# A change to a kernel

A Trainium2 kernel in raw Bass. Each change is traced through the code before it is run; then its result is given, and at the end why.

## The inputs

From the reference program:

~~~python
D_MODEL = 1024
BATCH = 1
SEQ = 256
DEPTH = 2
BLOCK = 128
HEAD_DIM = 64
N_HEADS_FOX = 16
N_HEADS_DIL = 16
WIDTH_FOX = N_HEADS_FOX * HEAD_DIM
WIDTH_DIL = N_HEADS_DIL * HEAD_DIM
DIL_PATTERNS = ((128, 1), (512, 4), (2048, 16))
N_HEADS_RET = 4
RET_QK_DIM = 256
RET_V_DIM = 512
RET_CHUNK = 128
ROT_BASE = 10000.0
EPS = 1e-6
NEG = -1e30
N_EVEN = (DEPTH + 1) // 2
N_ODD = DEPTH // 2
EVEN_IN = 4 * WIDTH_FOX + N_HEADS_FOX + 4 * WIDTH_DIL
EVEN_MIX = WIDTH_FOX + WIDTH_DIL
ODD_IN = 2 * N_HEADS_RET * RET_QK_DIM + 2 * N_HEADS_RET * RET_V_DIM
ODD_MIX = N_HEADS_RET * RET_V_DIM
f32 = jnp.float32
N_HEADS = 8
N_KV = 2
HPG = N_HEADS // N_KV
ATTN_W = N_HEADS * HEAD_DIM
KV_W = N_KV * HEAD_DIM
CONV_CH = D_MODEL - ATTN_W
CONV_W = 3
D_MIX = ATTN_W + CONV_CH
CMP_BLOCK = 32
CMP_STRIDE = 16
CMP_HIDDEN = 256
SEL_BLOCK = 64
SEL_TOPN = 16
WINDOW = 512
WIN_QBLOCK = 128
SEL_QCHUNK = 64
D_FF = 2816
N_EXPERTS = 8
TOP_K = 2
D_FF_EXPERT = 1408
N_DENSE = (DEPTH + 1) // 2
def setup_inputs(seed=0):
    out = dict(first_inputs(seed))
    for name, value in second_inputs(seed + 1).items():
        if name != "x":
            out[name + "_2"] = value
    return out
def setup_inputs(seed=0):
    import zlib
    import numpy as np
    out = dict(_drawn_inputs(seed))
    spreads = {}
    factors = {'even_norm': 4.29, 'cmp_pos_2': 4.638, 'cmp_b1_2': 8.0, 'cmp_b2_2': 8.0, 'odd_norm': 8.0}
    for name, (base, spread) in spreads.items():
        noise = np.random.default_rng([zlib.crc32(name.encode()), seed]).standard_normal(out[name].shape)
        drawn = base * np.exp(spread * noise) if base else spread * noise
        out[name] = jnp.asarray(drawn.astype(out[name].dtype))
    for name, factor in factors.items():
        out[name] = (out[name] * factor).astype(out[name].dtype)
    return out
~~~

## The kernel

This version passes the check below. Parts that the changes do not touch are left out, as marked.

~~~python
from contextlib import ExitStack
import numpy as np
import concourse.bass as bass
from concourse import mybir
P = 128
S = 256
NT = S // P
D = 1024
KD = D // P
SLOT = 2048
RING = 3
HD = 64
# ... lines 13 to 19 left out
FT = 22
NE = 8
PAIRS = NE // 2
NSMALL = 16 + 2 * 24 + NE
NEG = -1e30
SCALE = HD ** -0.5
ALPHA = (2 * DEPTH) ** 0.25
EPS, LN_EPS = 1e-6, 1e-5
F32 = mybir.dt.float32
F32R = mybir.dt.float32r
ALU = mybir.AluOpType
ACT = mybir.ActivationFunctionType
AX = mybir.AxisListType
EV_V, EV_G = (8, 20), (24, 28)
EV_OUT = 32
OD_QK, OD_V, OD_G, OD_OUT = 40, 48, 56, 64
L_IN = (72, 124)
I_KC, I_U, I_W1, I_C, I_B = 4, 5, 7, 11, 13
L_WO = (87, 139)
# ... lines 39 to 44 stand in the diff
C_ROW = C_CMP + 2 * NCMP
C_RANK = C_ROW + 2
C_IOTA = C_RANK + NE
N_CONST = C_IOTA + P
E_DIL = 0
E_CUM = E_DIL + 384
O_RET = 0
O_COS = O_RET + RH * 384
O_SIN = O_COS + S
N_EXTRA = O_SIN + S
V_EVEN, V_ODD = 0, 8
V_LN = 16
V_BF = V_LN + 4 * 16
V_POS = V_BF + 16
V_B1 = V_POS + 64
V_B2K = V_B1 + 8
V_B2V = V_B2K + 2
V_CONV = V_B2V + 128
N_VEC = V_CONV + 24
def shape_constants():
# ... lines 65 to 73 left out
    count = sum(((dist >= 0) & (dist % r == 0) & (dist <= w)).astype(np.float64)
                for w, r in ((128, 1), (512, 4), (2048, 16)))
    even[:, E_DIL:E_DIL + 384] = np.where(count > 0, np.log(np.maximum(count, 1)) / SCALE, NEG)
# ... lines 77 to 88 left out
    inv = (1.0 / (10000.0 ** np.linspace(0.0, 1.0, P))).astype(np.float32)
    ang = inv[:, None] * np.arange(S, dtype=np.float32)[None, :]
    odd[:, O_COS:O_COS + S] = np.cos(ang.astype(np.float64))
    odd[:, O_SIN:O_SIN + S] = np.sin(ang.astype(np.float64))
    c[:, C_RANK:C_RANK + NE] = NE - np.arange(NE)
    c[:, C_IOTA:C_IOTA + P] = np.arange(P)
    return c, np.stack([even, odd])
class Ticks:
    def __init__(self, eng, sem):
        self.eng, self.sem, self.n = eng, sem, 0
    def __call__(self, ins):
        ins.then_inc(self.sem, 1)
        self.n += 1
    def sync(self):
        self.eng.wait_ge(self.sem, self.n)
def build(nc, a, out):
    ctx = ExitStack()
    with ctx:
        def sb(name, shape, dt=F32):
# ... lines 108 to 114 stand in the diff
        y_at = nc.sbuf_base
        y_hi, y_lo = sb("y_hi", [P, FT, S], F32R), sb("y_lo", [P, FT, S], F32R)
        y_spare = [nc.alloc_sbuf_tensor_at(f"y_spare{j}", [P, FT, S], F32, offset=y_at + 4 * FT * S * j) for j in range(2)]
        x = sb("x", [P, NT, D])
        const = sb("const", [P, N_CONST])
        vec = sb("vec", [P, N_VEC])
        small_hi, small_lo = sb("small_hi", [P, KD, NSMALL], F32R), sb("small_lo", [P, KD, NSMALL], F32R)
        arena = sb("arena", [P, 8192])
        prob = sb("prob", [P, 2 * AHEAD, 384])
        over = sb("over", [P, 2, NT, P])
        probT = sb("probT", [P, 2, 384])
        stat = sb("stat", [P, 2 * AHEAD, 6])
        tiny = sb("tiny", [P, 256])
        part = sb("part", [P, 2, 512])
        extra = sb("extra", [P, N_EXTRA])
        def view(at, shape):
            n = int(np.prod(shape))
            names = " ".join("abc"[:len(shape)])
            return arena[:, at:at + n].rearrange(f"p ({names}) -> p {names}", **dict(zip("abc", shape)))
# ... lines 134 to 151 left out
        xc_hi, xc_lo = (t[:, 8:12, :].rearrange("p a b -> p (a b)")[:, 0:960]
                        .rearrange("p (a b c) -> p a b c", a=2, b=16) for t in (y_hi, y_lo))
        hid = extra[:, 0:120].rearrange("p (a b c) -> p a b c", a=2, b=2)
        kc2 = extra[:, 120:150]
        hid_rows = extra[0:2 * NCMP, 512:1024]
        vc2 = extra[0:NCMP, 160:288].rearrange("p (a b) -> p a b", a=2)
        gates = extra[:, 288:336].rearrange("p (a b) -> p a b", a=NT)
        c8 = part[:, 0, 0:S]
        g_ps = [ctx.enter_context(nc.psum_tensor(f"g_ps{j}", [P, 512], F32)) for j in range(3)]
        a_ps = [ctx.enter_context(nc.psum_tensor(f"a_ps{j}", [P, 512], F32)) for j in range(4)]
        o_ps = ctx.enter_context(nc.psum_tensor("o_ps", [P, 512], F32))
        zero_col = sb("zero_col", [P, 1])
        logits = extra[0:NE, 512:512 + S]
        f_acc = view(0, (NT, D))
        o_sb = view(2048, (2, D))
        upto = view(6144, (NT, S))
        sel = view(6656, (NT, 2, P))
        sel_g = view(7168, (NT, 2, P))
        back = view(7680, (2, S))
        ranks = extra[:, 336:400].rearrange("p (a b c) -> p a b c", a=2, b=NT)
        ranks_now = extra[:, 400:408].rearrange("p (a b c) -> p a b c", a=2, b=NT)
        loops = sb("loops", [1, 1], mybir.dt.int32)
        def gate_view(s):
            flat = prob[:, :, :].rearrange("p a b -> p (a b)")
            return flat[:, (s % 3) * 512:(s % 3 + 1) * 512]
        oyT = view(0, (16, S))
# ... lines 178 to 184 stand in the diff
        const_in, vec_in, small_in, x_in = sem("const_in"), sem("vec_in"), sem("small_in"), sem("x_in")
        extra_in, rows_in, w2_in, final_in = sem("extra_in"), sem("rows_in"), sem("w2_in"), sem("final_in")
        small_hi_done, small_done = sem("small_hi_done"), sem("small_done")
        act_own, dve_own, pool_own = sem("act_own"), sem("dve_own"), sem("pool_own")
        n_z, root_in, root_done = sem("n_z"), sem("root_in"), sem("root_done")
        n_tr, n_ev, n_hi, n_lo, h_done = sem("n_tr"), sem("n_ev"), sem("n_hi"), sem("n_lo"), sem("h_done")
        narrow_full = sem("narrow_full")
        f_in, f_exp, f_ln, f_log, f_cum, f_c8 = (sem("f_" + n) for n in ("in", "exp", "ln", "log", "cum", "c8"))
        sc_full, mx_done, ex_done, over_done = (sem(n) for n in ("sc_full", "mx_done", "ex_done", "over_done"))
        tr_done, pv_done, o_free = (sem(n) for n in ("tr_done", "pv_done", "o_free"))
        pt_done = [sem("pt_even"), sem("pt_odd")]
        gate_done, y_made, y_split = sem("gate_done"), sem("y_made"), sem("y_split")
        r_sc, r_dec, r_out, r_norm, r_tr, r_hi, r_lo = (
            sem("r_" + n) for n in ("sc", "dec", "out", "norm", "tr", "hi", "lo"))
        r_y, r_ev = sem("r_y"), sem("r_ev")
        z_pad, xc_made, xc_hi_done, xc_split = sem("z_pad"), sem("xc_made"), sem("xc_hi_done"), sem("xc_split")
        hid_copied, hid_turned, kv_full, kc_done, gates_done = (
            sem(n) for n in ("hid_copied", "hid_turned", "kv_full", "kc_done", "gates_done"))
        m_logits, m_copied = sem("m_logits"), sem("m_copied")
        m_d, m_exp, m_on, m_rank, upto_in, m_loops = (sem("m_" + n) for n in ("d", "exp", "on", "rank", "upto_in", "loops"))
        m_now, m_sel, m_x, m_xhi, m_xlo = (sem("m_" + n) for n in ("now", "sel", "x", "xhi", "xlo"))
        m_tr, m_back, m_ytr, m_yhi, m_y, m_osb, m_sct, m_acc = (
            sem("m_" + n) for n in ("tr", "back", "ytr", "yhi", "y", "osb", "sct", "acc"))
        out_done = sem("out_done")
        g_slots = [s for a0, n in ([(0, 32), (40, 24), (91, 22)]
                                   + [(L_IN[l] + c, n) for l in range(DEPTH) for c, n in ((0, 7), (I_W1, 1), (I_W1 + 3, 1), (I_C, 4))]
                                   + [(MOE + 33 * i, 22) for i in range(PAIRS)]) for s in range(a0, a0 + n)]
        g_nth = {s: sum(1 for r in g_slots if r < s and r % 3 == s % 3) for s in g_slots}
        A_L = (16, 28)
        Y_L, Y_FFN = (8, 8 + 6 + FT), 8 + 6
# ... lines 215 to 241 left out
                                         first=br in (0, 2), last=br in (1, 2),
                                         k_ready=(kc_done, l + 1) if c else None,
                                         v_ready=(g_free[j], nth + 1) if c else None))
            return jobs
        def spans(jb):
            return ((0, NCMP), (NCMP, NCMP)) if jb["mask"] == "cmp" else ((0, P), (P, S))
        pair_g = [sum(1 for m in range(FT) if (MOE + m) % 3 == j) for j in range(3)]
        def loops_of(eng):
            eng.wait_ge(m_loops, 1)
            return eng.value_load(loops[0:1, 0:1], min_val=PAIRS - 1, max_val=2 * PAIRS - 1)
        T_BANK = (o_ps, a_ps[3])
        G_AFTER = ((0,), (1,), (2, 3), (4,))
        L_STEPS = {0: (4,), 1: (5,), 2: (6,), 3: (7, 8), 4: (9, 10), 5: (11,), 6: (12,), 8: (13,), 9: (14,)}
        STEP_ROWS, STEP_TURN, STEP_KV = 4, 5, 6
        GATHER = (1, 3, 5, 7)
        block = ctx.enter_context(nc.Block())
        from_x, from_y = (x_hi, x_lo), (y_hi, y_lo)
        @block.sync
        def _(sp):
# ... lines 261 to 280 stand in the diff
        @block.gpsimd
        def _(pool):
            own = Ticks(pool, pool_own)
            pool.dma_start(small_raw, a["small"]).then_inc(small_in, 16)
            pool.dma_start(extra[:, :], a["extra"][0]).then_inc(extra_in, 16)
            own(pool.memset(zero_col[:, :], 0.0))
            own(pool.memset(tiny[:, 226:228], -0.5))
            own.sync()
            pool.memset(c8, 0.0).then_inc(z_pad, 1)
            roots = []
            def root():
                roots.append(0)
                pool.wait_ge(root_in, len(roots))
                pool.tensor_tensor(tiny[:, 228:230], tiny[:, 224:226], tiny[:, 226:228], ALU.pow).then_inc(root_done, 1)
            def split_x(i):
                for b in range(4):
                    pool.wait_ge(n_hi, 4 * i + b + 1)
                    pool.tensor_tensor(x_lo[:, 2 * b:2 * b + 2, :], xT[:, 2 * b:2 * b + 2, :],
                                       x_hi[:, 2 * b:2 * b + 2, :].bitcast(F32), ALU.subtract).then_inc(n_lo, 1)
            def split_y(made, count, src, at, n, turn=0):
                pool.wait_ge(made, count)
                own(pool.tensor_tensor(y_hi[:, at:at + n, :], src,
                                       zero_col[:, 0:1].unsqueeze(2).to_broadcast([P, n, S]), ALU.add))
                pool.wait_ge(pool_own, own.n + FT * turn)
# ... lines 305 to 310 left out
            def token_h(i, tiles=range(NT)):
# ... lines 312 to 316 left out
                for t in tiles:
                    ins = pool.tensor_tensor(x[:, t, :], x[:, t, :], row[:, 1, :], ALU.add)
# ... lines 319 to 343 left out
            for l in range(DEPTH):
# ... lines 345 to 363 left out
                if l == 0:
                    for m in range(FT):
# ... lines 366 to 378 left out
        def _(pe):
# ... lines 380 to 390 left out
            def weights(s, shape):
                kw = dict(zip("kc", shape))
                return pick((w_hi[s % RING], w_lo[s % RING]), lambda t: t[:, :].rearrange("p (k c) -> p k c", **kw))
            coming = []
            def rows_slot(s):
                pe.wait_ge(lo_done, s + 1)
# ... lines 397 to 413 left out
            def token_slot(s):
                pe.wait_ge(lo_done, s + 1)
# ... lines 416 to 418 left out
            def out_slot(s0, halves, n):
                s, c, h = s0 + n, n % 4, n // 4
                pe.wait_ge(lo_done, s + 1)
# ... lines 422 to 445 left out
            def attention(jobs, a0, outs_read, between):
                def scores(i, jb):
# ... lines 448 to 452 left out
                    for t, (at, keys) in enumerate(spans(jb)):
                        for h in range(2):
                            mm = mm32(a_ps[h][:, at:at + keys], jb["q"][h][:, t * P:(t + 1) * P],
                                      jb["k"][h][:, 0:keys], stop=jb["fox"] is None)
                        if jb["fox"] is not None:
# ... lines 458 to 463 left out
                def turn(i, jb):
# ... lines 465 to 493 left out
                for i in range(len(jobs) + 3):
                    if i < len(jobs):
                        scores(i, jobs[i])
                    if 2 <= i < len(jobs) + 2:
                        turn(i - 2, jobs[i - 2])
# ... lines 499 to 591 left out
            def feed_forward(s0):
                for m in range(FT):
                    rows_slot(s0 + m)
                for c in range(FT // 2):
                    s = s0 + FT + c
                    pe.wait_ge(lo_done, s + 1)
                    pe.wait_ge(y_split, Y_FFN + 2 * c + 2)
                    w = weights(s, (2, D))
                    for k in range(2):
                        for t in range(NT):
                            for n in range(2):
                                mm = parts_mm(a_ps[2 * t + n][:, :],
                                              pick(from_y, lambda u: u[:, 2 * c + k, t * P:(t + 1) * P]),
                                              pick(w, lambda u: u[:, k, n * 512:(n + 1) * 512]), c == 0 and k == 0,
                                              c == FT // 2 - 1 and k == 1)
                    mm.then_inc(used, 1)
            transposed_norm(2)
            for l in range(DEPTH):
# ... lines 610 to 616 left out
                def compress(kind, h):
# ... lines 618 to 621 left out
                    pe.wait_ge(lo_done, s + 1)
# ... lines 623 to 699 left out
            def experts(i, last):
# ... lines 701 to 705 left out
                def turn_hidden(c):
                    if c == 0:
                        pe.wait_ge(m_acc, 1 + 4 * i)
                    if c >= 2:
                        pe.wait_ge(m_y, c - 1 + FT // 2 * i)
                    for m in (2 * c, 2 * c + 1):
                        j = (MOE + m) % 3
                        pe.wait_ge(g_free[j], g_nth[MOE + m] + 1 + pair_g[j] * i)
                        tr = turned(a_ps[2 + c % 2][:, (m % 2) * P:(m % 2 + 1) * P], hidden_at(m))
                    tr.then_inc(m_ytr, 1)
                for m in range(FT):
                    s, e = MOE + m, m // 11
                    pe.wait_ge(lo_done, s + 1 + 33 * i)
# ... lines 719 to 726 left out
                for c in range(FT // 2):
                    s = MOE + FT + c
                    pe.wait_ge(lo_done, s + 1 + 33 * i)
                    pe.wait_ge(m_y, c + 1 + FT // 2 * i)
# ... lines 731 to 737 left out
                    if c == 0:
                        turn_hidden(FT // 2 - 1)
# ... lines 740 to 744 left out
                        else:
                            pe.wait_ge(m_xlo, 4 + q + 4 * i)
                        gather(q, o_ps)
                pe.wait_ge(m_back, 1 + i)
                pe.wait_ge(m_osb, 4 + 4 * i)
                for t in range(NT):
                    for n in range(2):
                        for e in range(2):
                            mm = mm32(a_ps[2 * t + n][:, :], back[:, e, t * P:(t + 1) * P],
                                      o_sb[:, e, n * 512:(n + 1) * 512], e == 0, e == 1)
                mm.then_inc(m_sct, 1)
            before = loops_of(pe)
            with pe.Fori(0, before) as i:
                experts(i, False)
            experts(before, True)
        @block.scalar
        def _(act):
            own = Ticks(act, act_own)
# ... lines 763 to 774 stand in the diff
                act.activation(dst, src, ACT.Copy).then_inc(g_free[s % 3], 1)
                ahead(s)
            def hi_x(i):
                for b in range(4):
                    act.wait_ge(n_ev, 4 * i + b + 1)
                    act.activation(x_hi[:, 2 * b:2 * b + 2, :], xT[:, 2 * b:2 * b + 2, :], ACT.Copy).then_inc(n_hi, 1)
            def attention(jobs, a0, between):
                def exps(i, h):
                    n, slot = 2 * (a0 + i) + h, 2 * ((a0 + i) % AHEAD) + h
                    act.wait_ge(mx_done, n + 1)
                    for t, (at, keys) in enumerate(spans(jobs[i])):
                        pr = prob[:, slot, at:at + keys]
                        ins = act.activation(pr, pr, ACT.Exp, bias=stat[:, slot, t:t + 1], scale=-1.0,
                                             accum_out=stat[:, slot, 2 + t:3 + t])
                    ins.then_inc(ex_done, 1)
                def copy_odd(i):
                    m = a0 + i
                    act.wait_ge(tr_done, 2 * m + 2)
                    if m >= 1:
                        act.wait_ge(pv_done, m)
                    p, w = (NCMP, S) if jobs[i]["mask"] == "cmp" else (P, 384)
                    act.activation(probT[0:p, 1, 0:w], a_ps[3][0:p, 0:w], ACT.Copy).then_inc(pt_done[1], 1)
# ... lines 797 to 805 left out
            split_hi(0, 0, 0)
            hi_x(0)
            for s in (1, 2):
                split_hi(s, 0, s)
            act.wait_ge(small_in, 16)
            act.activation(small_hi[:, :, :], small_raw, ACT.Copy).then_inc(small_hi_done, 1)
            act.wait_ge(n_lo, 4)
            def even_slot(s):
# ... lines 814 to 818 left out
                elif m < 8:
                    ins = act.activation(qkv[b][m // 4][:, 2 * (m % 4):2 * (m % 4) + 2, :], src, ACT.Copy)
                else:
                    for t in range(NT):
                        ins = act.activation(qkv[b][2][t][:, (m - 8) * S:(m - 7) * S], src[:, t, :], ACT.Copy)
                ins.then_inc(g_free[s % 3], 1)
                ahead(s)
# ... lines 826 to 837 left out
            for b in (0, 64):
                ins = act.activation(c8[b:b + HF, :], a_ps[1][0:HF, 0:S], ACT.Copy, scale=-1.0 / SCALE)
# ... lines 840 to 844 left out
            attention(pairs_even(1), 8, lambda i: even_slot(24 + i) if i < 8 else ahead(EV_OUT + i - 8))
            for n in range(3, 8):
                ahead(EV_OUT + n)
            hi_x(1)
            act.wait_ge(n_lo, 8)
            for s in range(OD_QK, OD_QK + 8):
                ahead(s)
            for m in range(8):
                copy_slot(OD_V + m, rv[:, :, m * S:(m + 1) * S])
            def gate_slot(u):
# ... lines 855 to 859 left out
                ahead(s)
# ... lines 861 to 863 left out
            def copy_turned(b):
                act.wait_ge(r_tr, b + 1)
                act.activation(oyT[:, 2 * b:2 * b + 2, :], T_BANK[b % 2][:, :].rearrange("p (a b) -> p a b", a=2),
                               ACT.Copy).then_inc(r_ev, 1)
# ... lines 868 to 871 left out
            for n in range(8):
                ahead(OD_OUT + n)
# ... lines 874 to 876 left out
            for l in range(DEPTH):
# ... lines 878 to 889 left out
                for g in range(NKV):
                    for d in range(2):
                        ins = act.activation(skd[64 * d:64 * d + 64, :, g, :],
                                             g_ps[s % 3][64 * g:64 * g + 64, :].rearrange("p (a b) -> p a b", a=2),
                                             ACT.Copy)
                ins.then_inc(g_free[s % 3], 1)
                ahead(s)
                copy_slot(s0 + 3, sv[:, :, :, :].rearrange("p t b d -> p t (b d)"))
                def between(i):
                    first = s0 + I_W1
                    for m in L_STEPS.get(i, ()):
                        if m == I_U:
                            act.wait_ge(xc_made, l + 1)
                            act.activation(xc_hi, xc, ACT.Copy).then_inc(xc_hi_done, 1)
                        if m in (I_U, I_U + 1):
                            copy_slot(s0 + m, cu[:, 2 * (m - I_U):2 * (m - I_U) + 2, :])
                        else:
                            ahead(s0 + m)
                    if i == STEP_ROWS:
                        act.wait_ge(used, first + 4)
                        act.activation(hid_rows, g_ps[first % 3][0:2 * NCMP, :], ACT.Copy).then_inc(hid_copied, 1)
# ... lines 911 to 920 left out
                for s in range(L_WO[l], L_WO[l] + 4):
                    ahead(s)
# ... lines 923 to 926 left out
                if l == 0:
                    for m in range(FT):
                        hidden(FFN_IN + m, FFN_IN + m)
                        ahead(FFN_IN + m)
                    for s in range(FFN_DOWN, FFN_DOWN + 11):
                        ahead(s)
                else:
                    act.wait_ge(m_d, 1)
                    act.activation(tiny[:, 100:102], tiny[:, 98:100], ACT.Exp).then_inc(m_exp, 1)
                    def next_x(q, count, bank=o_ps):
                        act.wait_ge(m_x, count)
                        act.activation(x_hi[:, 2 * q:2 * q + 2, :], bank[:, :].rearrange("p (a b) -> p a b", a=2),
                                       ACT.Copy).then_inc(m_xhi, 1)
                    before = loops_of(act)
                    for q in range(4):
                        next_x(q, q + 1, a_ps[q])
                    def experts(i, last):
                        act.wait_ge(m_tr, 1 + i)
                        act.activation(back[:, :, :], o_ps[:, :].rearrange("p (a b) -> p a b", a=2), ACT.Copy).then_inc(m_back, 1)
                        def y_high(c):
                            act.wait_ge(m_ytr, c + 1 + FT // 2 * i)
                            act.activation(y_hi[:, 2 * c:2 * c + 2, 0:P],
                                           a_ps[2 + c % 2][:, 0:S].rearrange("p (a b) -> p a b", a=2), ACT.Copy).then_inc(m_yhi, 1)
                        for m in range(FT):
                            s = MOE + m
                            if m % 2 == 0 and m >= 4:
# ... lines 953 to 959 stand in the diff
                            if c in (6, 10):
                                e = c // 10
# ... lines 962 to 968 stand in the diff
                    with act.Fori(0, before) as i:
                        experts(i, False)
                    experts(before, True)
        @block.vector
        def _(dve):
            own = Ticks(dve, dve_own)
            def split_lo(s, turn, slot):
                if s >= N_SLOTS:
                    return
# ... lines 978 to 987 stand in the diff
                    own.sync()
            roots = []
            def inverse_root():
                a_, y, t = (tiny[:, c:c + 2] for c in (224, 228, 230))
                roots.append(0)
                dve.wait_ge(root_done, len(roots))
                chain(lambda: dve.tensor_tensor(t, y, y, ALU.mult),
                      lambda: dve.tensor_tensor(t, t, a_, ALU.mult),
                      lambda: dve.tensor_scalar(t, t, -0.5, 1.5, ALU.mult, ALU.add),
                      lambda: dve.tensor_tensor(y, y, t, ALU.mult))
                return y
            def rms():
                for t in range(NT):
                    own(dve.tensor_tensor_reduce(z[:, t, :], x[:, t, :], x[:, t, :], 1.0, 0.0, ALU.mult, ALU.add,
                                                 tiny[:, 192 + t:193 + t]))
                own.sync()
                dve.tensor_scalar(tiny[:, 224:226], tiny[:, 192:194], 1.0 / D, EPS, ALU.mult, ALU.add).then_inc(root_in, 1)
                return inverse_root()
            def moments(src, eps):
# ... lines 1007 to 1015 left out
                dve.tensor_scalar(tiny[:, 224:226], var, eps, None, ALU.add).then_inc(root_in, 1)
# ... lines 1017 to 1022 left out
            def gain_rows(i, gain, bias):
                for b in range(4):
                    dve.wait_ge(n_tr, 4 * i + b + 1)
                    for j in range(2):
                        k = 2 * b + j
                        ins = dve.tensor_scalar(xT[:, k, :], a_ps[b][:, j * S:(j + 1) * S], vec[:, gain + k:gain + k + 1],
                                                None if bias is None else vec[:, bias + k:bias + k + 1],
                                                ALU.mult, *(() if bias is None else (ALU.add,)))
                    ins.then_inc(n_ev, 1)
                while later:
                    ahead(later.pop())
            later = []
            def add_residual(s0, halves, scale, between=None):
                for n in range(4 * halves):
                    if n >= 4 * (halves - 1):
# ... lines 1038 to 1040 left out
                        own(dve.scalar_tensor_tensor(xs, xs, scale, a_ps[c][:, :].rearrange("p (a b) -> p a b", a=2),
                                                     ALU.mult, ALU.add))
                    if n == 4 * halves - 1:
                        later.append(s0 + n)
                    else:
                        ahead(s0 + n)
# ... lines 1047 to 1049 left out
            def router():
# ... lines 1051 to 1068 left out
                best(on1, mx[0])
                chain(lambda: dve.scalar_tensor_tensor(lg, on1, NEG, lg, ALU.mult, ALU.add))
                best(on2, mx[1])
                dve.tensor_tensor(tiny[:, 98:100], mx[1], mx[0], ALU.subtract).then_inc(m_d, 1)
                dve.tensor_tensor(lg, on1, on2, ALU.add).then_inc(m_on, 1)
                dve.wait_ge(m_exp, 1)
                w1_, w2_, den = tiny[:, 102:104], tiny[:, 104:106], tiny[:, 106:108]
                chain(lambda: dve.tensor_scalar(den, tiny[:, 100:102], 1.0, None, ALU.add),
                      lambda: dve.reciprocal(w1_, den),
                      lambda: dve.tensor_tensor(w2_, w1_, tiny[:, 100:102], ALU.mult),
                      lambda: dve.tensor_tensor(on1, on1, wide(w1_), ALU.mult),
                      lambda: dve.tensor_tensor(on2, on2, wide(w2_), ALU.mult))
                for half in range(2):
                    own(dve.tensor_tensor(ranks[:, 1, :, half * NE:(half + 1) * NE], on1, on2, ALU.add))
                dve.wait_ge(h_done, 4)
                dve.memset(f_acc[:, :, :], 0.0).then_inc(m_acc, 1)
                dve.wait_ge(m_rank, 1)
                most = tiny[0:1, 110:111]
                chain(lambda: dve.tensor_tensor(gate, a_ps[1][:, 0:32].rearrange("p (a b) -> p a b", a=2)[:, :, 0:NE], lg, ALU.mult),
                      lambda: dve.tensor_scalar(ranks[:, 0, :, 0:NE], gate, -1.0, None, ALU.add),
                      lambda: dve.tensor_scalar(ranks[:, 0, :, NE:2 * NE], gate, -1.0 - P, None, ALU.add),
                      lambda: dve.tensor_reduce(most, a_ps[1][0:1, 32:32 + NE], AX.X, ALU.max),
                      lambda: dve.tensor_scalar(most, most, P + 0.5, float(PAIRS), ALU.is_gt, ALU.mult))
                dve.tensor_scalar(loops[0:1, 0:1], most, float(PAIRS - 1), None, ALU.add).then_inc(m_loops, 1)
            def select(at, count):
                dve.tensor_copy(ranks_now[:, :, :, :], ranks[:, :, :, at]).then_inc(m_now, 1)
                dve.wait_ge(m_now, 1 + count)
                iota = const[:, C_IOTA:C_IOTA + P]
                for t in range(NT):
                    for e in range(2):
                        r, g = (ranks_now[:, c, t, e:e + 1] for c in range(2))
                        dve.tensor_scalar(sel[:, t, e, :], iota, r, None, ALU.is_equal).then_inc(m_sel, 1)
                        dve.tensor_scalar(sel_g[:, t, e, :], iota, r, g, ALU.is_equal, ALU.mult).then_inc(m_sel, 1)
            def attention(jobs, a0, group_out, between):
                def largest(i, jb):
                    dve.wait_ge(sc_full, a0 + i + 1)
                    table = {"causal": const[:, C_CAUSAL:C_CAUSAL + 384], "dil": extra[:, E_DIL:E_DIL + 384],
                             "cmp": const[:, C_CMP:C_CMP + 2 * NCMP]}[jb["mask"]]
                    for h in range(2):
                        n, slot = a0 + i, 2 * ((a0 + i) % AHEAD) + h
                        if n >= AHEAD:
                            dve.wait_ge(tr_done, 2 * (n - AHEAD + 1))
                        for t, (at, keys) in enumerate(spans(jb)):
                            ins = dve.tensor_tensor_reduce(prob[:, slot, at:at + keys], a_ps[h][:, at:at + keys],
                                                           table[:, at:at + keys], -SCALE, 3e38, ALU.add, ALU.min,
                                                           stat[:, slot, t:t + 1])
                        ins.then_inc(mx_done, 1)
                def inverse_sums(i, jb):
# ... lines 1117 to 1121 left out
                    if jb["gate"] is not None:
# ... lines 1123 to 1157 left out
            for s in range(RING):
                split_lo(s, 0, s)
            dve.wait_ge(small_hi_done, 1)
            dve.tensor_tensor(small_lo[:, :, :], small_raw, small_hi[:, :, :].bitcast(F32), ALU.subtract).then_inc(small_done, 1)
            for s in range(4):
                ahead(s)
            f, u_, ab, e_, l_, lf = (tiny[:, c:c + 32] for c in (0, 32, 64, 96, 128, 160))
            dve.wait_ge(narrow_full, 1)
            for t in range(NT):
                own(dve.tensor_tensor(f[:, HF * t:HF * t + HF], a_ps[0][:, 32 * t:32 * t + HF], vec[:, V_BF:V_BF + HF], ALU.add))
# ... lines 1168 to 1172 left out
            dve.tensor_scalar(e_, e_, 1.0, None, ALU.add).then_inc(f_ln, 1)
# ... lines 1174 to 1176 left out
            for s in range(4, 12):
                ahead(s)
# ... lines 1179 to 1186 left out
            def with_gates(i):
                if i < 8:
                    if i < 4:
                        even_y(i, oT)
                    ahead(EV_G[0] + i)
                else:
                    ahead(EV_OUT + i - 8)
                    if i > 8:
                        even_y(i - 5, oT2)
            attention(pairs_even(0), 0, outputs_to(oT), lambda i: ahead(12 + i) if i < 11 else None)
            ahead(23)
# ... lines 1198 to 1202 left out
            ahead(EV_OUT + 3)
# ... lines 1204 to 1211 left out
            for s in range(OD_QK, OD_QK + 8):
# ... lines 1213 to 1222 left out
                own(dve.tensor_tensor(dst[:, 1, :], ss[:, 0, :], cc[:, 1, :], ALU.add))
                own.sync()
                ahead(s)
            for s in range(OD_V, OD_V + 8):
                ahead(s)
# ... lines 1228 to 1241 left out
            for h in range(RH):
                decayed(h)
                for u in G_AFTER[h]:
                    ahead(OD_G + u)
# ... lines 1246 to 1255 left out
            for u in range(5, 8):
                ahead(OD_G + u)
# ... lines 1258 to 1270 left out
            for l in range(DEPTH):
# ... lines 1272 to 1277 left out
                for s in range(s0, s0 + 4):
                    ahead(s)
# ... lines 1280 to 1283 left out
                def blocks(s, ps):
                    dve.wait_ge(used, s + 1)
                    for kind in range(2):
                        pos = V_POS + 32 * l + 16 * kind
                        for g in range(NKV):
                            for par in range(2):
                                for half in range(2):
                                    src = ps[64 * g:64 * g + 64, kind, :].rearrange(
                                        "p (n r two) -> p r n two", two=2, r=8)[:, :, half:half + NCMP, par]
                                    to = slice(64 * par, 64 * par + 64)
                                    ins = dve.tensor_tensor(
                                        xc[to, kind, 8 * half:8 * half + 8, g * NCMP:(g + 1) * NCMP], src,
                                        vec[to, pos + 8 * half:pos + 8 * half + 8].unsqueeze(2)
                                        .to_broadcast([64, 8, NCMP]), ALU.add)
# ... lines 1298 to 1308 left out
                def convolved(s, ps, k):
# ... lines 1310 to 1312 left out
                    for tap in range(3):
                        for q in range(2):
# ... lines 1315 to 1318 left out
                            else:
                                own(dve.scalar_tensor_tensor(yp[:, q, :], src, w, yp[:, q, :], ALU.mult, ALU.add))
# ... lines 1321 to 1323 left out
                def between(i):
                    if i == STEP_KV:
                        j, _ = kv_turn(l)
                        dve.wait_ge(kv_full, l + 1)
                        dve.tensor_scalar(kc2[:, :], g_ps[j][:, 0:30], vec[:, V_B2K + l:V_B2K + l + 1], None,
                                          ALU.add).then_inc(kc_done, 1)
                        dve.tensor_tensor(vc2[:, :, :], g_ps[j][0:NCMP, 128:256].rearrange("p (a b) -> p a b", a=2),
                                          vec[0:NCMP, V_B2V + 64 * l:V_B2V + 64 * (l + 1)].unsqueeze(1)
                                          .to_broadcast([NCMP, 2, HD]), ALU.add).then_inc(g_free[j], 1)
                    for m in L_STEPS.get(i, ()):
# ... lines 1334 to 1341 left out
                        ahead(s)
                def outputs(g):
                    if g < 4:
                        dve.tensor_copy(soT[:, g, :], o_ps[:, 0:S]).then_inc(o_free, 1)
                    else:
# ... lines 1347 to 1349 left out
                        dve.tensor_tensor(part[:, g % 2, 0:S], o_ps[:, 0:S], soT[:, g, :], ALU.add).then_inc(y_made, 1)
# ... lines 1351 to 1355 left out
                def hidden(s, u0, m, count):
                    j, yp = s % 3, part[:, m % 2, 0:S]
                    dve.wait_ge(gate_done, count)
                    dve.wait_ge(y_split, u0 - 1)
                    dve.tensor_tensor(yp, gate_view(s)[:, 0:S], g_ps[j][:, S:2 * S], ALU.mult).then_inc(g_free[j], 1)
                if l == 0:
                    for m in range(FT):
                        hidden(FFN_IN + m, Y_FFN + m, m, m + 1)
                        ahead(FFN_IN + m)
                    dve.wait_ge(h_done, 2)
                    for s in range(FFN_DOWN, FFN_DOWN + 10):
                        ahead(s)
                    later.append(FFN_DOWN + 10)
                    dve.wait_ge(used, FFN_DOWN + 11)
                    for t in range(NT):
                        for n in range(2):
                            xs = x[:, t, n * 512:(n + 1) * 512]
                            own(dve.scalar_tensor_tensor(xs, xs, ALPHA, a_ps[2 * t + n][:, :], ALU.mult, ALU.add))
# ... lines 1374 to 1377 left out
                before = loops_of(dve)
                def next_x(q, count, bank=o_ps):
                    dve.wait_ge(m_xhi, count)
                    dve.tensor_tensor(x_lo[:, 2 * q:2 * q + 2, :], bank[:, :].rearrange("p (a b) -> p a b", a=2),
                                      x_hi[:, 2 * q:2 * q + 2, :].bitcast(F32), ALU.subtract).then_inc(m_xlo, 1)
                for q in range(4):
                    next_x(q, q + 1, a_ps[q])
                def experts(i, last):
                    def y_low(c):
                        dve.wait_ge(m_yhi, c + 1 + FT // 2 * i)
                        dve.tensor_tensor(y_lo[:, 2 * c:2 * c + 2, 0:P],
                                          a_ps[2 + c % 2][:, 0:S].rearrange("p (a b) -> p a b", a=2),
                                          y_hi[:, 2 * c:2 * c + 2, 0:P].bitcast(F32), ALU.subtract).then_inc(m_y, 1)
                    for m in range(FT):
                        s = MOE + m
                        if m % 2 == 0 and m >= 4:
                            y_low((m - 4) // 2)
                        dve.wait_ge(gate_done, FT + m + 1 + FT * i)
                        if m >= 8:
# ... lines 1397 to 1403 stand in the diff
                    for c in range(11):
                        if c < 2:
                            y_low(9 + c)
                        if c in (6, 10):
                            e = c // 10
# ... lines 1409 to 1415 stand in the diff
                    dve.wait_ge(m_sct, 1 + i)
                    dve.wait_ge(m_acc, 1 + 4 * i)
                    for t in range(NT):
                        for n in range(2):
                            fa = f_acc[:, t, n * 512:(n + 1) * 512]
                            dve.tensor_tensor(fa, fa, a_ps[2 * t + n][:, :], ALU.add).then_inc(m_acc, 1)
                with dve.Fori(0, before) as i:
                    experts(i, False)
                experts(before, True)
                dve.wait_ge(m_acc, 5 + 4 * before)
                for t in range(NT):
                    own(dve.scalar_tensor_tensor(x[:, t, :], x[:, t, :], ALPHA, f_acc[:, t, :], ALU.mult, ALU.add))
                own.sync()
            layer_norm()
            dve.wait_ge(rows_in, 80)
            dve.wait_ge(n_z, 14)
            own(dve.tensor_tensor(x[:, 1, :], z[:, 1, :], row[:, 0, :], ALU.mult))
            own.sync()
            dve.tensor_tensor(x[:, 1, :], x[:, 1, :], row[:, 1, :], ALU.add).then_inc(h_done, 1)
def in_slots(w):
    n = w.shape[1] // S
    return w.reshape(KD, P, n, S).transpose(2, 1, 0, 3).reshape(n, P, SLOT)
def out_slots_of(w):
    h = w.shape[0] // D
    return w.reshape(h, KD, P, 4, S).transpose(0, 3, 2, 1, 4).reshape(4 * h, P, SLOT)
def ffn_slots(wg, wu, wd):
    gu = np.stack([wg.reshape(KD, P, FT, P), wu.reshape(KD, P, FT, P)], 3)
    return np.concatenate([gu.transpose(2, 1, 0, 3, 4).reshape(FT, P, SLOT),
                           wd.reshape(FT // 2, 2, P, D).transpose(0, 2, 1, 3).reshape(FT // 2, P, SLOT)])
def lay_out(i):
# ... lines 1446 to 1454 left out
    for l in range(DEPTH):
# ... lines 1456 to 1459 left out
        for kind in range(2):
            w.append(i["cmp_w1_2"][l, kind].reshape(2, KD, P, S).transpose(0, 2, 1, 3).reshape(2, P, SLOT))
# ... lines 1462 to 1475 left out
    pick = [[i[f"{n}_{c}_2"] if l is None else i[f"{n}_{c}_2"][l] for c in "gb"] for n, l in norms]
# ... lines 1477 to 1483 left out
            vec[:, V_POS + 32 * l + 16 * kind:V_POS + 32 * l + 16 * kind + 16] = tiles(i["cmp_pos_2"][l, kind])
            vec[:, V_B1 + 4 * l + 2 * kind:V_B1 + 4 * l + 2 * kind + 2] = tiles(i["cmp_b1_2"][l, kind])
            two = i["cmp_w2_2"][l, kind].reshape(2, P, HD).transpose(1, 0, 2)
            w2[l, :, kind, :, :HD] = two
            if kind == 0:
                w2[l, :, kind, :, HD:] = two
        vec[:, V_B2K + l] = np.tile(i["cmp_b2_2"][l, 0], 2)
        vec[:, V_B2V + 64 * l:V_B2V + 64 * (l + 1)] = i["cmp_b2_2"][l, 1][None]
        for tap in range(3):
            vec[:, V_CONV + 12 * l + 4 * tap:V_CONV + 12 * l + 4 * tap + 4] = tiles(i["conv_w_2"][l, tap])
    const, extra = shape_constants()
    return {
        "x": i["x"][0], "w": np.concatenate(w), "const": const, "extra": extra, "vec": vec, "w2": w2,
        "small": np.ascontiguousarray(np.concatenate(small, 1).reshape(KD, P, NSMALL).transpose(1, 0, 2)),
        "rows_final": np.ascontiguousarray(np.broadcast_to(i["final_norm"], (P, D))),
        "rows": np.ascontiguousarray(np.broadcast_to(np.array(pick)[:, :, None], (5, 2, P, D))),
    }
def kernel(**inputs):
# ... lines 1502 to 1508 stand in the diff
    r = run_bass_kernel_spmd(nc, [{k + "_dram": v for k, v in arrays.items()}], core_ids=[0])
    return r.results[0]["out_dram"]
~~~

## The check

Each version is built for the chip and then run in the instruction-level simulator with its race detector on. The run must end, and the outputs must be finite and agree with the reference within bounds. A version can fail by a data race, a semaphore race, a deadlock, NaN or inf, wrong values, a read of memory that it has not written, or a refusal by the build. The simulator fills memory that was never written with NaN and refuses most reads of bytes that still belong to an earlier tile. The race detector takes semaphore waits and drains, with what follows from them, as order. Queue order serves between TensorE's matmuls and transposes, except in the row-tile case below; on another engine it does not order a compute instruction's write after an earlier compute instruction's read, whatever the distance. It also counts as data races, when nothing orders them, two engines on one PSUM bank and 32-partition quadrant, reads included; two matmuls from different row tiles of one tiling mode into one bank and quadrant; and two Pool instructions in which different Q7 cores both read or both write the same 16 partitions, the cores being counted from each operand's start partition. A wait on an engine's compute instruction covers its earlier compute instructions. Most reads of SBUF or PSUM bytes last written under another tensor's name are refused, padding included.

## Change 1, to the kernel above

~~~diff
--- before.py
+++ after.py
@@ -39,6 +39,12 @@
 FFN_IN, FFN_DOWN = 91, 113
 MOE = 143
 N_SLOTS = MOE + PAIRS * 33
+PLACES = 4
+PAIR_PLACES = [0, 1, 2, 3] * 6 + [0, 1, 2] * 3
+PLACE = [s % PLACES for s in range(MOE)] + PAIR_PLACES * (PAIRS + 1)
+NTH_LOAD = [sum(1 for r in range(s) if PLACE[r] == PLACE[s]) for s in range(len(PLACE))]
+LAST_THERE = [max([r for r in range(s) if PLACE[r] == PLACE[s]], default=None) for s in range(len(PLACE))]
+PAIR_LOADS = [PAIR_PLACES.count(p) for p in range(PLACES)]
 C_ID = 0
 C_CAUSAL = C_ID + P
 C_CMP = C_CAUSAL + 384
@@ -108,7 +114,7 @@
             return ctx.enter_context(nc.sbuf_tensor(name, shape, dt))
         def sem(name):
             return ctx.enter_context(nc.semaphore(name))
-        raw = [sb(f"raw{j}", [P, SLOT]) for j in range(RING)]
+        raw = [sb(f"raw{j}", [P, SLOT]) for j in range(PLACES)]
         w_hi = [sb(f"w_hi{j}", [P, SLOT], F32R) for j in range(RING)]
         w_lo = [sb(f"w_lo{j}", [P, SLOT], F32R) for j in range(RING)]
         x_hi, x_lo = sb("x_hi", [P, KD, S], F32R), sb("x_lo", [P, KD, S], F32R)
@@ -178,7 +184,7 @@
         def hidden_at(m):
             return part[:, m % 8 // 4, (m % 4) * P:(m % 4 + 1) * P]
         ident = const[:, C_ID:C_ID + P]
-        raw_in = [sem(f"raw_in{j}") for j in range(RING)]
+        raw_in = [sem(f"raw_in{j}") for j in range(PLACES)]
         hi_done, lo_done = sem("hi_done"), sem("lo_done")
         used = sem("used")
         g_free = [sem(f"g_free{j}") for j in range(3)]
@@ -261,20 +267,16 @@
             sp.dma_start(x[:, :, :], a["x"].rearrange("(t p) d -> p t d", p=P)).then_inc(x_in, 16)
             sp.dma_start(const[:, :], a["const"]).then_inc(const_in, 16)
             sp.dma_start(vec[:, :], a["vec"]).then_inc(vec_in, 16)
-            for s in range(RING):
-                sp.dma_start(raw[s][:, :], a["w"][s]).then_inc(raw_in[s], 16)
-            with sp.Fori(1, N_SLOTS // RING) as i:
-                for j in range(RING):
-                    sp.wait_ge(lo_done, RING * (i - 1) + j + 1)
-                    sp.dma_start(raw[j][:, :], a["w"][RING * i + j]).then_inc(raw_in[j], 16)
-            for s in range(N_SLOTS // RING * RING, N_SLOTS):
-                sp.wait_ge(lo_done, s - RING + 1)
-                sp.dma_start(raw[s % RING][:, :], a["w"][s]).then_inc(raw_in[s % RING], 16)
+            for s in range(N_SLOTS):
+                if LAST_THERE[s] is not None:
+                    sp.wait_ge(lo_done, LAST_THERE[s] + 1)
+                sp.dma_start(raw[PLACE[s]][:, :], a["w"][s]).then_inc(raw_in[PLACE[s]], 16)
             more = loops_of(sp) - (PAIRS - 1)
-            with sp.Fori(0, more * (33 // RING)) as i:
-                for j in range(RING):
-                    sp.wait_ge(lo_done, N_SLOTS - RING + j + 1 + RING * i)
-                    sp.dma_start(raw[(N_SLOTS + j) % RING][:, :], a["w"][MOE + j + RING * i]).then_inc(raw_in[(N_SLOTS + j) % RING], 16)
+            with sp.Fori(0, more) as i:
+                for j in range(33):
+                    p = PLACE[N_SLOTS + j]
+                    sp.wait_ge(lo_done, LAST_THERE[N_SLOTS + j] + 1 + 33 * i)
+                    sp.dma_start(raw[p][:, :], a["w"][MOE + j + 33 * i]).then_inc(raw_in[p], 16)
             sp.wait_ge(h_done, 6)
             sp.dma_start(out.rearrange("b (t p) d -> p (b t) d", p=P), x[:, :, :]).then_inc(out_done, 16)
             sp.wait_ge(out_done, 16)
@@ -763,12 +765,13 @@
             def split_hi(s, turn, slot):
                 if s >= N_SLOTS:
                     return
-                act.wait_ge(raw_in[s % RING], 16 * (s // RING + 1) + 16 * turn)
+                p = PLACE[s]
+                act.wait_ge(raw_in[p], 16 * (NTH_LOAD[s] + 1) + 16 * PAIR_LOADS[p] * turn)
                 if s >= RING:
                     act.wait_ge(used, slot - RING + 1)
-                act.activation(w_hi[s % RING][:, :], raw[s % RING][:, :], ACT.Copy).then_inc(hi_done, 1)
+                act.activation(w_hi[s % RING][:, :], raw[PLACE[s]][:, :], ACT.Copy).then_inc(hi_done, 1)
             def ahead(s, turn=0):
-                split_hi(s + RING, turn, s + RING * (1 + turn))
+                split_hi(s + RING, turn, s + RING + 33 * turn)
             def copy_slot(s, dst):
                 act.wait_ge(used, s + 1)
                 src = g_ps[s % 3][:, :].rearrange("p (a b) -> p a b", a=2)
@@ -953,7 +956,7 @@
                                 y_high((m - 4) // 2)
                             act.wait_ge(used, s + 1 + 33 * i)
                             act.activation(gate_view(s)[:, 0:P], g_ps[s % 3][:, 0:P], ACT.Silu).then_inc(gate_done, 1)
-                            ahead(s, 11 * i)
+                            ahead(s, i)
                         for c in range(11):
                             if c < 2:
                                 y_high(9 + c)
@@ -962,7 +965,7 @@
                                 act.wait_ge(used, MOE + FT + (6 if e == 0 else 11) + 33 * i)
                                 act.activation(o_sb[:, e, 0:512], a_ps[2 * e][:, :], ACT.Copy).then_inc(m_osb, 1)
                             if not (last and c >= 8):
-                                ahead(MOE + FT + c, 11 * i)
+                                ahead(MOE + FT + c, i)
                             if c in GATHER and not last:
                                 q = GATHER.index(c)
                                 next_x(q, 5 + q + 4 * i)
@@ -978,10 +981,10 @@
                 dve.wait_ge(hi_done, slot + 1)
                 if s >= RING:
                     dve.wait_ge(used, slot - RING + 1)
-                dve.tensor_tensor(w_lo[s % RING][:, :], raw[s % RING][:, :], w_hi[s % RING][:, :].bitcast(F32),
+                dve.tensor_tensor(w_lo[s % RING][:, :], raw[PLACE[s]][:, :], w_hi[s % RING][:, :].bitcast(F32),
                                   ALU.subtract).then_inc(lo_done, 1)
             def ahead(s, turn=0):
-                split_lo(s + RING, turn, s + RING * (1 + turn))
+                split_lo(s + RING, turn, s + RING + 33 * turn)
             def chain(*steps):
                 for step in steps:
                     own(step())
@@ -1397,7 +1400,7 @@
                             dve.wait_ge(m_ytr, (m - 8) // 2 + 1 + FT // 2 * i)
                         dve.tensor_tensor(hidden_at(m), gate_view(s)[:, 0:P], g_ps[s % 3][:, P:2 * P],
                                           ALU.mult).then_inc(g_free[s % 3], 1)
-                        ahead(s, 11 * i)
+                        ahead(s, i)
                         if m == 11 and not last:
                             dve.wait_ge(m_tr, 1 + i)
                             select(bass.ds(2 * i + 2, 2), 1 + i)
@@ -1409,7 +1412,7 @@
                             dve.wait_ge(used, MOE + FT + (6 if e == 0 else 11) + 33 * i)
                             dve.tensor_copy(o_sb[:, e, 512:D], a_ps[2 * e + 1][:, :]).then_inc(m_osb, 1)
                         if not (last and c >= 8):
-                            ahead(MOE + FT + c, 11 * i)
+                            ahead(MOE + FT + c, i)
                         if c in GATHER and not last:
                             q = GATHER.index(c)
                             next_x(q, 5 + q + 4 * i)
@@ -1502,7 +1505,8 @@
     import concourse.bacc as bacc
     from concourse.bass_utils import run_bass_kernel_spmd
     arrays = lay_out(inputs)
-    nc = bacc.Bacc("TRN2", target_bir_lowering=False, num_devices=1)
+    nc = bacc.Bacc("TRN2", target_bir_lowering=False, num_devices=1,
+                   dynamic_dma_scratch_size=8192)
     aps = {k: nc.dram_tensor(k + "_dram", v.shape, F32, kind="ExternalInput").ap() for k, v in arrays.items()}
     out = nc.dram_tensor("out_dram", (1, S, D), F32, kind="ExternalOutput").ap()
     build(nc, aps, out)
~~~

### Trace

1. The hunks in order.
 - Constants: PLACES=4, PAIR_PLACES, PLACE, NTH_LOAD, LAST_THERE and PAIR_LOADS.
 - Buffers: `raw` grows from 3 to 4 tensors of [P, 2048] F32.
 - Semaphores: `raw_in` grows from 3 to 4.
 - Sync block: 275 unrolled loads into `raw[PLACE[s]]`, then a `Fori(0, more)` of 33 loads.
 - Scalar `split_hi`/`ahead`: the raw_in wait and the raw source change; `turn` now counts pairs, and the slot is `s + RING + 33 * turn`.
 - Two scalar call sites pass `i` instead of `11 * i`.
 - Vector `split_lo`/`ahead` and its two call sites change the same way.
 - Bacc gets `dynamic_dma_scratch_size=8192`.

2. The tables. N_SLOTS = 143 + 4·33 = 275. PAIR_PLACES has 24 + 9 = 33 entries, and PAIR_LOADS = [9, 9, 9, 6], which sums to 33. PLACE has 143 + 5·33 = 308 entries, so the highest index used, N_SLOTS + 32 = 307, is in range. Slots 140, 141, 142 sit at places 0, 1, 2. Slot 143 is at place 0, 144 at 1, 145 at 2 and 146 at 3, whose previous user is 139.

3. Can a load wait on a split that cannot happen yet? The nearest reuse distance decides. Slots 0 to 3 wait for nothing. Slot 4 waits for lo_done ≥ 1, slot 5 for ≥ 2. At the seam, 143 waits for 141, 144 for 142, 145 for 143, and 146 for 140. Inside a pair, index 24 (place 0) follows index 20, and 27 follows 24. Index 33, the next pair's first, follows 30. Place 3 at index 36 follows index 23. The smallest distance is 3, which is the old ring's distance, so load s never needs a split later than s-3. The loads are issued in slot order, which is the order of use, so the consumer's next slot is never stuck behind a later one. No cycle arises here.

4. Overwriting raw. The last readers of a place are the Copy, which increments hi_done, and the subtract, which increments lo_done after `dve.wait_ge(hi_done, slot + 1)`. The new load waits for `lo_done, LAST_THERE[s] + 1`. lo_done rises once per slot on one engine, so that value covers the subtract of the last occupant and, through hi_done, the Copy. This closes the write-after-read for all four places.

5. Reading raw. The Scalar wait is `16 * (NTH_LOAD[s] + 1) + 16 * PAIR_LOADS[p] * turn`.
 - Slot 3: place 3, NTH 0, waits raw_in[3] ≥ 16.
 - Slot 143: place 0 had 0, 4, …, 140, which is 36 loads, so the wait is 16·37 = 592, and load 143 is the 37th.
 - Middle trip, i=1, m=0: `ahead(MOE, 1)` splits s=146 with turn 1. Place 3 had 3, 7, …, 139, which is 35 loads. The wait is 16·36 + 96 = 672, or 42 loads. The real slot is 179, and six place-3 loads lie in pair 0, so it is load number 35 + 6 + 1 = 42.
 - Crossing, i=0, c=10: s = 143+32+3 = 178, index 35 and so index 2 of the next pair, place 2. NTH counts 36 + 9 = 45, so the wait is 736. The 46th place-2 load is slot 178 itself.
 Each place is periodic by PAIR_LOADS per 33 slots, so later trips hold too.

6. Could two DMAs in flight share raw_in[p]? The Trainium skill's DMA page says shared increments can mix and that only a full count proves landing. A second load to place p is issued after lo_done of the previous one. That follows hi_done and hence the Scalar wait for the previous full count. Only one load per semaphore is in flight, so no semaphore race is found.

7. The w_hi/w_lo side keeps index `s % RING`. A pair has 33 slots, divisible by 3, so the static s gives the right buffer on every trip. The former slot was s + 3·(1 + 11i) = s + 3 + 33i, and the new one is the same number. The `used` and `hi_done` waits therefore keep their values. Every call with turn 0 gives s + 3 as before. The printed nonzero-turn calls on both engines now pass `i`; a leftover `11 * i` would break the count, but none stands in the printed lines.

8. The tail of Sync. loops is 3 or 7, so `more` is 0 or 4. The former body ran 11·more trips of 3, the new one more trips of 33: 132 loads or none either way. Trip 0, j=0: place 0, and its last user in 242..274 is index 30, slot 272, so the wait is 273. For j=3 the last user is 242+23 = 265, so the wait is 266. For j=4, place 0 was last used by 275, so the wait is 276. Trip 3, j=32 loads w[143+32+99] = w[274], the last row, so no access runs out of bounds. Place 2 there was last used at 304; 305 + 99 = 404. The total is 275+132 = 407 slots, and 143 + 33·8 = 407 are consumed. For more=0 the consumers take 143 + 33·4 = 275.
 Could Sync block at `m_loops` too early? It stands after all 275 loads, as it did before. The final pass omits `ahead` for c ≥ 8, which matches those totals.

9. Space. The added raw is 2048·4 = 8192 bytes per partition. The SBUF page gives the DMA scratch as 16 KiB, and the new argument makes it 8192, freeing 8192 bytes. The change nets to zero.
 Printed tensors: raw 32768, w 49152, x_hi/x_lo 16384, y 45056, x 8192, const 2720, vec 1288, small 4608, arena 32768, over 2048, probT 3072, tiny 1024, part 4096 and extra 8192 give 211368. With AHEAD=3, prob adds 9216 and stat 144, giving about 220736 with the two small ones. The limit is about 229376 - 8192, or about 221,000. AHEAD and some lines are left out, but the zero net growth does not depend on them.
 `y_at = nc.sbuf_base` is read after raw is placed, so the y_spare aliases still coincide with y_hi and y_lo.

10. Is 8192 enough for the Pool queue's descriptors? The printed Pool DMAs are `small` and `extra`, 128 partitions with rows of a few KiB. By the layout, the rows tensors would be about 256 runs of 4 KiB, or 16 per engine. The skill's hang page warns of too many descriptors for the carveout. These counts are small, but the exact ring limit is not stated and some Pool DMAs are left out. The heavy weight stream is on Sync, which uses no SBUF ring. A modest doubt remains.

11. New memory and operands. raw[3] is first written by load 3, under its own name, before the Copy for slot 3 waits for 16. The Copy and the subtract keep their shapes, engines and dtypes. One more semaphore leaves the printed total near 90. The 33 dynamic DMAs use the same address form as the former three.

12. Weighing. No ordering or count fault was found. The riskiest new access is the DMA overwrite of `raw[PLACE[s]]` across the pair seam, closed by `sp.wait_ge(lo_done, LAST_THERE[s] + 1)`, with the reader held by the NTH_LOAD/PAIR_LOADS wait. The remaining risk is a build refusal over the halved scratch. The forecast is a pass.

Verdict before the run: it passes the check (chance of passing: 88 in 100).

### Result

The version deadlocked.

~~~text
DeadlockException: Deadlock detected!
simulate(): machine quiescent with 5 timeline(s) still parked — deadlock:
  The program has branches, so an instruction said to be still to come may never run.
  Core 0: SP is stuck at I-15561 (FusedRegOps, just before kernel.py:279): lo_done (Sem105) is 275 and must be >= 276. Everything found on this core that adds to it has run; DVE I-15493 (TensorTensor, kernel.py:984) is the last in program order.
  Core 0: ACT is stuck at I-15545 (EventSemaphore, just after kernel.py:966): barrier_Pool_Activation_PE_DVE_SP_release (Sem97) is 0 and must be >= 1. PL I-15554 (EventSemaphore) would add 4, but comes 1 instruction after I-15553, where PL is stuck.
  Core 0: PL is stuck at I-15553 (EventSemaphore, just after kernel.py:320): barrier_Pool_Activation_PE_DVE_SP_gather (Sem96) is 3 and must be >= 4. SP I-15550 (Drain, just after kernel.py:281) would add 1, but comes 90 instructions after I-15561, where SP is stuck.
  Core 0: PE is stuck at I-15547 (EventSemaphore, just after kernel.py:388): barrier_Pool_Activation_PE_DVE_SP_release (Sem97) is 0 and must be >= 1. PL I-15554 (EventSemaphore) would add 4, but comes 1 instruction after I-15553, where PL is stuck.
  Core 0: DVE is stuck at I-15549 (EventSemaphore, just after kernel.py:1437): barrier_Pool_Activation_PE_DVE_SP_release (Sem97) is 0 and must be >= 1. PL I-15554 (EventSemaphore) would add 4, but comes 1 instruction after I-15553, where PL is stuck.
~~~

## Trying a fix

SP waits for lo_done >= 276. That is j=4 on trip 0 of the `Fori(0, more)` body, since LAST_THERE[279] is 275. lo_done stands at 275, and DVE, ACT, PE and PL are at the end barrier, so only four pairs ran: `loops` held 3 and `more` was 0. The body was nevertheless entered, so this loop runs once even for a zero count. The former body hid that: its three waits, 273 to 275, were satisfiable. The new 33-load body, `for j in range(33):`, asks for a split that never comes. One repair is a loop whose count is never zero. Loading pair 3 inside it gives one or five trips. Repeating the expert rows in "w" keeps the row address linear. Every other `Fori` bounded by `before` has at least three trips.

~~~diff
--- before.py
+++ after.py
@@ -268,14 +268,14 @@
             sp.dma_start(const[:, :], a["const"]).then_inc(const_in, 16)
             sp.dma_start(vec[:, :], a["vec"]).then_inc(vec_in, 16)
-            for s in range(N_SLOTS):
+            for s in range(N_SLOTS - 33):
                 if LAST_THERE[s] is not None:
                     sp.wait_ge(lo_done, LAST_THERE[s] + 1)
                 sp.dma_start(raw[PLACE[s]][:, :], a["w"][s]).then_inc(raw_in[PLACE[s]], 16)
-            more = loops_of(sp) - (PAIRS - 1)
+            more = loops_of(sp) - (PAIRS - 2)
             with sp.Fori(0, more) as i:
                 for j in range(33):
-                    p = PLACE[N_SLOTS + j]
-                    sp.wait_ge(lo_done, LAST_THERE[N_SLOTS + j] + 1 + 33 * i)
-                    sp.dma_start(raw[p][:, :], a["w"][MOE + j + 33 * i]).then_inc(raw_in[p], 16)
+                    s = N_SLOTS - 33 + j
+                    sp.wait_ge(lo_done, LAST_THERE[s] + 1 + 33 * i)
+                    sp.dma_start(raw[PLACE[s]][:, :], a["w"][s + 33 * i]).then_inc(raw_in[PLACE[s]], 16)
             sp.wait_ge(h_done, 6)
             sp.dma_start(out.rearrange("b (t p) d -> p (b t) d", p=P), x[:, :, :]).then_inc(out_done, 16)
@@ -1497,5 +1497,5 @@
     const, extra = shape_constants()
     return {
-        "x": i["x"][0], "w": np.concatenate(w), "const": const, "extra": extra, "vec": vec, "w2": w2,
+        "x": i["x"][0], "w": np.concatenate(w + [np.concatenate(w)[MOE:]]), "const": const, "extra": extra, "vec": vec, "w2": w2,
         "small": np.ascontiguousarray(np.concatenate(small, 1).reshape(KD, P, NSMALL).transpose(1, 0, 2)),
         "rows_final": np.ascontiguousarray(np.broadcast_to(i["final_norm"], (P, D))),
~~~

The static loads end at slot 241, and one trip supplies 242 to 274, each with a reachable wait. Five trips reach slot 406, and "w" then has 407 rows. The `m_loops` wait moves earlier, yet slot 241's load already depends on expert-pair splits, which follow the router, so no cycle arises. SBUF is unchanged, while DRAM holds 132 more rows. The remaining risks are the left-out layout and a fault hidden behind the final store; a pass is likely. Chance of passing: 90 in 100.

The patched version passed the check.

The run confirms that the loop with one trip for four pairs ends with correct values. The five-trip path for eight pairs was not exercised by these inputs, where `more` was 0 in change 1 and is 1 in the patched version, and the patched version was not run on a chip. The patch cures the fault and keeps the four places. It costs 132 duplicated rows of "w" in DRAM, and pair 3's loads now stand behind the `m_loops` wait.

## Why change 1 failed

The deciding rule is that a wait inside a loop body must be reachable on every trip that the engine really makes, and this `Fori` made one at a count of zero. Likely it tests its bound only after a trip; the message shows the entry but does not name the rule. The first kernel was protected because the 275 splits that exist could meet all three waits of its surplus trip, 273 to 275, and because nothing read what that trip loaded. The hang page of the Trainium skill names unsatisfiable semaphore waits as a cause of kernel hangs, so a chip running these instructions would likely hang too (not run).

The trace in hindsight. Step 8 went wrong. It said the new body ran "132 loads or none either way" and computed the fatal number itself: "For j=4, place 0 was last used by 275, so the wait is 276." It assumed that `sp.Fori(0, more)` with `more` = 0 skips its body, and quoted nothing for that.

The printed code gave a way to test the assumption's cost: walk one trip anyway, and compare each wait with the 275 splits that exist. The old kernel's passing could not show that zero trips are skipped, because it would pass either way.

Step 12's "No ordering or count fault was found" falls with it. The place tables of step 2, the raw_in waits of step 5 and the slot numbers of step 7 hold; the patched version passed with all of them in use. The scratch doubt of step 10 is not what failed, since the build accepted 8192.

To carry over. When a change adds or alters a runtime-bounded raw `Fori` whose count can be zero, walk one trip at that zero count and check that every wait in it can still be met and that what it writes does no harm; an old body that passed may only have tolerated the extra trip.
